# A change to a kernel

A Trainium2 kernel in raw Bass. Each change is traced through the code before it is run; then its result is given, and at the end why.

## The inputs

From the reference program:

~~~python
D_MODEL = 1024
BATCH = 1
SEQ = 256
DEPTH = 2
N_EVEN = (DEPTH + 1) // 2
N_ODD = DEPTH // 2
A_WIDTH = D_MODEL // 2
A_GROUP = 128
A_GROUPS = A_WIDTH // A_GROUP
A_CHUNK = 128
LN_EPS = 1e-5
B_WIDTH = D_MODEL // 2
B_HEAD = 64
B_HEADS = B_WIDTH // B_HEAD
LORA_W = 64
LORA_A = 64
LORA_G = 128
GN_EPS = 64e-5
SHIFT_W = 3 * B_WIDTH + LORA_W + LORA_A + LORA_G
EVEN_IN = 2 * A_WIDTH + SHIFT_W
C_HEAD = 64
C_HEADS = D_MODEL // C_HEAD
C_PATTERNS = ((128, 1), (512, 4), (2048, 16))
Q_BLOCK = 128
NEG_INF = -1e30
D_FF = 2816
CONV_WIDTH = 3
RMS_EPS = 1e-6
N_EVEN_2 = (DEPTH + 1) // 2
N_ODD_2 = DEPTH // 2
N_SUB = 3
FFN_RES = 0.5
D_FF_2 = ((8 * D_MODEL // 3 + 127) // 128) * 128
POOL_WINDOWS = (2, 4, 8, 16)
POOL_GROUPS = len(POOL_WINDOWS)
POOL_DIM = D_MODEL // 2
POOL_GROUP_DIM = POOL_DIM // POOL_GROUPS
D_SSM = D_MODEL
SSD_HEADDIM = 64
SSD_HEADS = D_SSM // SSD_HEADDIM
SSD_GROUPS = 2
D_STATE = 128
CONV_K = 4
CONV_DIM = D_SSM + 2 * SSD_GROUPS * D_STATE
def setup_inputs(seed=0):
    out = dict(first_inputs(seed))
    for name, value in second_inputs(seed + 1).items():
        if name != "x":
            out[name + "_2"] = value
    for name, value in third_inputs(seed + 2).items():
        if name != "x":
            out[name + "_3"] = value
    return out
def setup_inputs(seed=0):
    import zlib
    import numpy as np
    out = dict(_drawn_inputs(seed))
    spreads = {}
    factors = {'ev_ln_g': 5.213,
     'ev_ln_b': 4.75,
     'ev_b_s': 3.521,
     'ev_w2': 6.523,
     'ev_a0': 2.914,
     'ev_k_k': 8.0,
     'ev_k_a': 6.025,
     'ev_gn_g': 6.441,
     'ev_gn_b': 5.47,
     'od_norm': 8.0,
     'pool_scale_2': 5.388,
     'ssd_conv_b_2': 6.823,
     'ssd_d_2': 6.97,
     'ssd_norm_g_2': 3.486,
     'mla_q_norm_g_2': 8.0,
     'mla_kv_norm_g_2': 7.605,
     'gla_out_norm_3': 3.205,
     'conv_b_3': 4.033}
    for name, (base, spread) in spreads.items():
        noise = np.random.default_rng([zlib.crc32(name.encode()), seed]).standard_normal(out[name].shape)
        drawn = base * np.exp(spread * noise) if base else spread * noise
        out[name] = jnp.asarray(drawn.astype(out[name].dtype))
    for name, factor in factors.items():
        out[name] = (out[name] * factor).astype(out[name].dtype)
    return out
~~~

## The kernel

This version passes the check below. Parts that the changes do not touch are left out, as marked.

~~~python
from contextlib import ExitStack
import numpy as np
import concourse.bass as bass
from concourse import mybir
F32 = mybir.dt.float32
F32R = mybir.dt.float32r
I32 = mybir.dt.int32
ALU = mybir.AluOpType
ACT = mybir.ActivationFunctionType
P = 128
T = 256
NCH = T // P
D = 1024
KD = D // P
# ... lines 15 to 17 left out
UNIT = TILES * P
SLOTS = 3
HALF_E = float(np.exp(-0.5))
STREAM = [
# ... lines 22 to 28 left out
BASE = {}
UNITS = 0
for _n, _k, _c in STREAM:
    BASE[_n] = UNITS
# ... lines 33 to 57 left out
def shape_constants():
# ... lines 59 to 72 left out
    tt, kk = np.arange(T)[:, None], np.arange(T)[None, :]
# ... lines 74 to 99 left out
class Steps:
# ... lines 101 to 107 left out
    def at(self, name):
        return self.known[name] if self.known is not None else 1
def three_blocks(nc, dram, out, counts):
    S = Steps(counts)
    stack = ExitStack()
    with stack:
# ... lines 114 to 118 left out
        w_hi = sb("w_hi", [P, SLOTS, UNIT], F32R)
        w_lo = sb("w_lo", [P, SLOTS, UNIT], F32R)
# ... lines 121 to 144 left out
        with ExitStack() as over:
            p_hi = over.enter_context(nc.sbuf_tensor("p_hi", [P, KD, T], F32R))
            over.enter_context(nc.sbuf_tensor("below_a", [P, T], F32))
            a_hi = over.enter_context(nc.sbuf_tensor("a_hi", [P, 4, T], F32R))
            a_lo = over.enter_context(nc.sbuf_tensor("a_lo", [P, 4, T], F32R))
# ... lines 150 to 160 left out
        h_hi = sb("h_hi", [P, KD, T], F32R)
        h_lo = sb("h_lo", [P, KD, T], F32R)
        ps = [stack.enter_context(nc.psum_tensor(f"ps{i}", [P, 512], F32)) for i in range(8)]
        w_full = [sem(f"w_full{i}") for i in range(SLOTS)]
        hi_ready, unit_done = sem("hi_ready"), sem("unit_done")
        lo_ready = [sem(f"lo_ready{i}") for i in range(SLOTS)]
# ... lines 167 to 175 left out
        def after(name):
            return steps[name.split(":")[0]], S.at(name)
        def step(name):
            S.mark(name)
            return steps[name.split(":")[0]], 1
# ... lines 181 to 184 left out
        def V(name, j=0, n=1):
            return vec[:, VCOL[name] + j:VCOL[name] + j + n]
# ... lines 187 to 202 left out
        count = {n: c for n, _, c in STREAM}
# ... lines 204 to 210 left out
        def hi(act, n, i=0):
            if not isinstance(i, int) or n < UNITS:
                act.wait_ge(w_full[n % SLOTS], 16 * (n // SLOTS + 1) + i * 16)
                if n >= SLOTS:
                    act.wait_ge(unit_done, n - SLOTS + 1 + i * 3)
                act.activation(w_hi[:, n % SLOTS], ring[:, n % SLOTS], ACT.Copy).then_inc(hi_ready, 1)
        def lo(dve, n, i=0):
            if not isinstance(i, int) or n < UNITS:
                dve.wait_ge(hi_ready, n + 1 + i * 3)
                dve.tensor_tensor(w_lo[:, n % SLOTS], ring[:, n % SLOTS], w_hi[:, n % SLOTS],
                                  ALU.subtract).then_inc(lo_ready[n % SLOTS], 1)
        def lo_half(dve, n, half):
# ... lines 223 to 227 left out
            if half == 1:
                done.then_inc(lo_ready[n % SLOTS], 1)
        def product(pe, o, w, a_hi, a_lo, first, last, **kw):
            pe.matmul(o, w[0], a_hi, start=first, stop=False, **kw)
            pe.matmul(o, w[0], a_lo, start=False, stop=False, **kw)
            return pe.matmul(o, w[1], a_hi, start=False, stop=last, **kw)
        def a_unit(pe, n, bank, i=0, blocks=2, ks=KD, parts=None, mid=None):
            pe.wait_ge(lo_ready[n % SLOTS], n // SLOTS + 1 + i)
            s = n % SLOTS
            if parts:
                for k in range(ks):
                    pe.wait_ge(*after(f"act:{parts}.hi{k}"))
                    for b in range(2):
                        c, o = (2 * k + b) * P, ps[bank][:, b * T:(b + 1) * T]
                        pe.matmul(o, w_hi[:, s, c:c + P], h_hi[:, k], start=b == 0 and k == 0, stop=False,
                                  skip_group_check=True)
                        pe.matmul(o, w_lo[:, s, c:c + P], h_hi[:, k], start=False, stop=False, skip_group_check=True)
                for k in range(ks):
                    if k % 2 == 0:
                        pe.wait_ge(*after(f"dve:{parts}.lo{k // 2}"))
                    for b in range(2):
                        c, o = (2 * k + b) * P, ps[bank][:, b * T:(b + 1) * T]
                        done = pe.matmul(o, w_hi[:, s, c:c + P], h_lo[:, k], start=False, stop=b == 1 and k == ks - 1,
                                         skip_group_check=True)
# ... lines 252 to 258 left out
            done.then_inc(unit_done, 1)
        def a_unit_by_token(pe, n, bank):
            pe.wait_ge(lo_ready[n % SLOTS], n // SLOTS + 1)
# ... lines 262 to 270 left out
            done.then_inc(unit_done, 1)
        def down_block(b, far, banks=(2, 3, 4, 5)):
            return ps[6][:, 0:T] if far and b == 7 else ps[banks[b // 2]][:, (b % 2) * T:(b % 2 + 1) * T]
        def b_unit(pe, n, i, a_hi, a_lo, first, last, tag=None, far=False, banks=(2, 3, 4, 5)):
            pe.wait_ge(lo_ready[n % SLOTS], n // SLOTS + 1 + i)
# ... lines 276 to 280 left out
            for kk, b in tiles:
                c = (8 * kk + b) * P
                done = product(pe, down_block(b, far, banks), (w_hi[:, s, c:c + P], w_lo[:, s, c:c + P]), a_hi(kk), a_lo(kk),
                               first and kk == 0 and (b % 2 == 0 or far and b == 7), last and kk == 1 and b % 2 == 1,
                               skip_group_check=True)
                if tag and kk == 1 and b in ((1, 3, 5, 6) if far else (1, 3, 5)):
                    done.then_inc(*step(f"pe:{tag}.b{b // 2}"))
            done.then_inc(unit_done, 1)
        def norm_act(act, tag, src, kb, size, eps, ready, shift=None, dst=0, split=True, between=None):
# ... lines 290 to 308 left out
        def norm_act_parts(act, tag, kb, shift=None, dst=0):
# ... lines 310 to 317 left out
        def norm_pool(pool, tag):
            for q in range(3):
                pool.wait_ge(*after(f"act:{tag}.sq{q}"))
                pool.tensor_tensor(hf[:, 2 * q], hf[:, 2 * q], hf[:, 2 * q + 1],
                                   ALU.add).then_inc(*step(f"pool:{tag}.pair{q}"))
        def keep_warm(pe, n, bank=1):
# ... lines 324 to 358 left out
        def norm_dve(dve, tag, src, kb, gain, shift=None, dst=0, split=True, to=None):
# ... lines 360 to 364 left out
        def norm_dve_parts(dve, tag, src, kb, gain, shift=None, dst=0, split=True, to=None):
# ... lines 366 to 371 left out
            for q in range(kb // 2 if split else 0):
                dve.wait_ge(*after(f"act:{tag}.hi{2 * q + 1}"))
                k = dst + 2 * q
                if shift is None:
                    done = dve.tensor_tensor(h_lo[:, k:k + 2], hf[:, k:k + 2], h_hi[:, k:k + 2], ALU.subtract)
                else:
                    for j in range(2):
                        done = dve.scalar_tensor_tensor(out=h_lo[:, k + j], in0=hf[:, k + j], scalar=shift(k + j),
                                                        in1=h_hi[:, k + j], op0=ALU.add, op1=ALU.subtract)
                done.then_inc(*step(f"dve:{tag}.lo{q}"))
        DOWN_BANKS = {"dil": (2, 3, 0, 1), "mla": (2, 3, 0, 1)}
        def residual_dve(dve, tag, last_unit, factor=None, between=None):
            for q, (k, n) in enumerate(square_tiles(tag, KD)):
# ... lines 385 to 387 left out
                dve.wait_ge(*(after(f"pe:{tag}.b{q}") if q < 3 + far else (unit_done, last_unit + 1)))
                banks = DOWN_BANKS.get(tag, (2, 3, 4, 5))
                for b in range(k, k + n):
                    o = down_block(b, far, banks)
                    if factor is None and n == 1:
                        done = dve.tensor_tensor(x[:, b], o, x[:, b], ALU.add)
                    elif factor is not None:
                        done = dve.scalar_tensor_tensor(out=x[:, b], in0=o, scalar=factor(b), in1=x[:, b],
                                                        op0=ALU.mult, op1=ALU.add)
                if factor is None and n == 2:
                    done = dve.tensor_tensor(x[:, k:k + 2], ps[banks[q]][:].rearrange("p (a b) -> p a b", a=2),
                                             x[:, k:k + 2], ALU.add)
# ... lines 400 to 407 stand in the diff
                end = l == count[name] - 1
                b_unit(pe, BASE[name] + l, 0, lambda kk: e_hi[:, 2 * l + kk - KD] if far else h_hi[:, (2 * l + kk + shift) % KD],
                       lambda kk: e_lo[:, 2 * l + kk - KD] if far else h_lo[:, (2 * l + kk + shift) % KD],
                       l == 0, end, tag if end else None)
        def between_of(s):
            n = last_unit[s] + (1 if s.startswith("ffn") else 2)
            return n if n < UNITS else None
        def b_stage_act(act, name, owed=0):
            for l in range(count[name] - owed):
                hi(act, BASE[name] + l + SLOTS)
        def b_stage_dve(dve, name, owed=0):
            for l in range(count[name] - owed):
                lo(dve, BASE[name] + l + SLOTS)
        def groups(eng, name, first, number, body):
            b = BASE[name]
            peel = 3 if zbase[name] < 3 and first == 0 else 0
            for l in range(first, first + peel):
                body(b + l, 0)
            turns = (number - peel) // 3
            if turns > 1:
                with eng.Fori(0, turns, 1) as i:
                    for j in range(3):
                        body(b + first + peel + j, i)
                peel += 3 * turns
            for l in range(first + peel, first + number):
                body(b + l, 0)
        def a_stage_pe(pe, name, parts, ch, by_token=0, half_last=False, ks=KD, before={}):
# ... lines 435 to 443 left out
            for l in range(ch, ch + by_token):
# ... lines 445 to 448 left out
        def a_stage_act(act, name, off, ch, tok=None, by_token=0, half_last=False, behind={}):
            b = BASE[name]
            def one(n, i):
                act.wait_ge(unit_done, n + 1 + i * 3)
# ... lines 453 to 456 left out
            if half_last:
                n = b + ch - 1
                act.wait_ge(unit_done, n + 1)
# ... lines 460 to 462 left out
            for l in range(ch, ch + by_token):
                act.wait_ge(unit_done, b + l + 1)
# ... lines 465 to 469 left out
        def a_stage_dve(dve, name, ch=None, behind={}):
# ... lines 471 to 475 left out
            dve.wait_ge(z_free, zbase[name] + count[name])
        MODS = {"ffn0": 0, "ffn1": 1, "ffn2": 2, "ffn3": 3}
        FFN_TURNS = 9
# ... lines 479 to 481 left out
        def mod_dve(dve, f, j, i):
# ... lines 483 to 487 left out
            if j == 1:
                dve.wait_ge(m_done, 2 * FFN_TURNS * f + 2 + i * 2)
                dve.tensor_tensor(mod[:, bass.ds(36 * f + i * 4, 4)], m_sum[:],
                                  vec[:, bass.ds(VCOL["mod_b_2"] + 36 * f + i * 4, 4)], ALU.add).then_inc(m_part, 1)
# ... lines 492 to 528 left out
        def ffn_act(act, name):
            f = int(name[3:])
            conv = name in conv_ffns
            def up(m, n, i):
                e = m % 2
                act.wait_ge(unit_done, n + 1 + i * 3)
# ... lines 535 to 564 left out
        def ffn_dve(dve, name):
            f = int(name[3:])
            conv = name in conv_ffns
            def up(m, n, i):
                e = m % 2
                if conv:
# ... lines 571 to 573 left out
                    for half in range(2):
                        dve.scalar_tensor_tensor(out=acc[:, e, half, 1:T], in0=zs[:, e, half, 0:T - 1],
                                                 scalar=vat("fcw" + name[3:], 44 + 22 * half + m + i * 2),
                                                 in1=acc[:, e, half, 1:T], op0=ALU.mult,
                                                 op1=ALU.add).then_inc(taps_done, 1)
                    for half in range(2):
                        dve.wait_ge(taps_done, k + half + 1 + i * 8)
                        dve.scalar_tensor_tensor(out=acc[:, e, half, 2:T], in0=zs[:, e, half, 0:T - 2],
                                                 scalar=vat("fcw" + name[3:], 22 * half + m + i * 2),
                                                 in1=acc[:, e, half, 2:T], op0=ALU.mult,
                                                 op1=ALU.add).then_inc(taps_done, 1)
# ... lines 585 to 621 left out
        def ffn_pool_owed(pool, n):
            if n < UNITS:
                pool.wait_ge(lo_ready[(n - 1) % SLOTS], (n - 1) // SLOTS + 1)
                lo(pool, n)
        EB, EW = 5632, 9216
# ... lines 627 to 645 left out
        ev_ar = carve(EW, 4, NCH, 2, P)
        ev_be = carve(EW + 2048, 4, NCH, P)
        ev_ka = carve(EW + 3072, 4, NCH, P)
        ev_v = carve(EW + 4096, NCH, 512)
        ev_bk = carve(EW + 5120, 2, 512)
        ev_bonus = carve(EW + 10752, 4, T)
        ev_m4 = [carve(EW + 6656, 8, 4, P), carve(5120, 8, 4, P)]
        ev_xx = carve(1024, 16, 2, P)
        ev_mt = [carve(EW + 6144, 4, P), carve(EW + 11776, 4, P)]
        ev_y = hf[:].rearrange("p a b -> p (a b)").rearrange("p (m t) -> p m t", m=16)
        ev_r = carve(EW + 2048, 8, 64)
        ev_u = carve(EW + 2560, 8, 64)
        ev_o = carve(EW + 3072, 4, T)
        ev_z = carve(EW + 11776, 4, 64)
        hroot = sb("hroot", [P, 2, NCH * 8])
        ev_f = sb("ev_f", [P, 4])[:]
# ... lines 662 to 670 left out
        def bank(i, *shape):
            names = "abcde"[:len(shape)]
            return ps[i][:, 0:int(np.prod(shape))].rearrange(
                f"p ({' '.join(names)}) -> p {' '.join(names)}", **dict(zip(names[1:], shape[1:])))
        def by_block(ap, nb):
            return ap.unsqueeze(1).broadcast_to([P, nb, ap.shape[-1]])
        def by_token(ap, n):
            return ap.unsqueeze(len(ap.shape)).broadcast_to([*ap.shape, n])
        def ev_act_loads(act):
            s = load_sem("ev")
# ... lines 681 to 690 left out
            pool.wait_ge(load_sem("ev"), 96)
# ... lines 692 to 716 left out
                    pe.wait_ge(load_sem("ev"), 96)
# ... lines 718 to 756 left out
        def ev_pe(pe):
# ... lines 758 to 776 left out
            pe.wait_ge(*after("dve:ev.kk"))
# ... lines 778 to 791 left out
            pe.wait_ge(*after("dve:ev.kk"))
            pe.wait_ge(*after("act:gla.biasrow"))
            for m in range(16):
                c, h = m // 8, m % 8
                r = slice(64 * (h % 2), 64 * (h % 2) + 64)
# ... lines 797 to 799 left out
                ar = ev_ar[r, h // 2, c]
# ... lines 801 to 804 left out
            pe.wait_ge(*after("act:ev.bk"))
            pe.wait_ge(*after("dve:ev.ya"))
            for g in range(4):
                for q in range(4):
                    c, h = g // 2, 2 * q + g % 2
                    r = slice(64 * (h % 2), 64 * (h % 2) + 64)
# ... lines 811 to 816 stand in the diff
                    n = 4 * l + g
                    pe.wait_ge(*after(f"pool:ev.mt{n}"))
                    pe.wait_ge(*after(f"dve:ev.xx{l}_{g}"))
                    if n >= 2:
                        pe.wait_ge(*after(f"act:ev.y{n - 2}"))
                    w = P if l < 5 else 64
                    for q in range(4):
                        done = pe.matmul(bank(n % 2, 4, P)[:, q, 0:w], ev_mt[g % 2][:, q], ev_xx[:, 4 * g + q, 0, 0:w],
                                         start=True, stop=True)
                    done.then_inc(*step(f"pe:ev.y{n}"))
# ... lines 827 to 876 stand in the diff
                    done = pe.matmul(sums[:, 8 * c + 2 * b:8 * c + 2 * b + 2], hf[:, b, c * P:(c + 1) * P],
                                     blk64[:, 0:P:64], start=True, stop=True)
            done.then_inc(*step(f"pe:{tag}ss"))
        def head_over(pe, tag, first):
            pe.wait_ge(*after(f"dve:{tag}rs"))
            for h in range(8):
                for c in range(NCH):
                    done = pe.matmul(bank(first + h // 4, 2, T)[64 * (h % 2):64 * (h % 2) + 64, h // 2 % 2, c * P:(c + 1) * P],
                                     hroot[:, 1, 8 * c + h:8 * c + h + 1].broadcast_to([P, 64]), ident,
                                     start=True, stop=True)
            done.then_inc(*step(f"pe:{tag}over"))
# ... lines 888 to 899 stand in the diff
                        done = pe.matmul(o[0:64, q, 1, 64:P], ev_y[:, m, 0:64], ev_xx[:, m, 1, 64:P], start=True, stop=True)
                        continue
                    pe.matmul(o[:, q, 0], ev_xx[:, m, 1], ev_y[:, m], start=True, stop=True)
                    done = pe.matmul(o[:, q, 1], ev_y[:, m], ev_xx[:, m, 1], start=True, stop=True)
            done.then_inc(*step(f"pe:ev.xx{l}_{g}"))
        def ev_act_early(act):
            raw, pm = ev_raw, ev_pm
            for l in range(EV_UNITS):
                n = BASE["ev_in"] + l
                act.wait_ge(unit_done, n + 1)
# ... lines 910 to 926 left out
                if l == 6:
                    act.wait_ge(*after("dve:ev.kk0"))
                    act.wait_ge(unit_done, BASE["ev_in"] + 1)
# ... lines 930 to 950 left out
                if l == 10:
                    act.wait_ge(*after("pe:ev.f"))
                    act.activation(ev_f, ps[7][:, 0:4], ACT.Exp, scale=-HALF_E).then_inc(*step("act:ev.f"))
# ... lines 954 to 957 left out
        def ev_act(act):
# ... lines 959 to 972 left out
            act.activation(h_hi[:, 0:4], ev_ya, ACT.Copy).then_inc(*step("act:ev.yahi"))
# ... lines 974 to 977 left out
            for l in range(6):
                for g in range(4):
                    n = 4 * l + g
                    act.wait_ge(*after(f"pe:ev.y{n}"))
                    if l == 0 and g == 0:
                        act.wait_ge(*after("pe:ev.bonus"))
                        act.wait_ge(*after("dve:ev.kk"))
# ... lines 985 to 999 left out
        def ev_dve_early(dve):
            raw, pm = ev_raw, ev_pm
            for l in range(EV_UNITS):
                lo(dve, BASE["ev_in"] + l + SLOTS)
                if l == 2:
                    dve.wait_ge(*after("pe:ev.mean"))
                    dve.scalar_tensor_tensor(out=ev_xc, in0=by_block(ps[6][:, 0:T], 4), scalar=-1.0 / 512, in1=raw[:, 0:4],
                                             op0=ALU.mult, op1=ALU.add).then_inc(*step("dve:ev.xc"))
                if 3 <= l < 10:
                    for b in ORDER[2 * l - 6:2 * l - 4]:
                        dve.wait_ge(*after(f"act:ev.p{b}"))
                        dve.scalar_tensor_tensor(out=pm[:, b, 1:T], in0=raw[:, raw_of[b], 0:T - 1], scalar=V("ev_mu", b),
                                                 in1=pm[:, b, 1:T], op0=ALU.mult, op1=ALU.add).then_inc(*step(f"dve:ev.p{b}"))
# ... lines 1013 to 1021 left out
                if l == 6:
                    dve.wait_ge(*after("dve:ev.v1"))
                    for b in range(4):
                        done = dve.tensor_scalar(ev_xc[:, b], ev_xc[:, b], V("ev_ln_g", b), V("ev_ln_b", b), ALU.mult, ALU.add)
                    done.then_inc(*step("dve:ev.vn"))
                if l == 7:
                    dve.wait_ge(*after("act:ev.a"))
                    for b in range(4):
                        done = dve.tensor_scalar(hf[:, 4 + b], ev_a[:, b], V("ev_k_a", b), omka[:, b:b + 1], ALU.mult, ALU.add)
# ... lines 1031 to 1033 left out
                if l == 8:
# ... lines 1035 to 1038 left out
                    for b in range(4):
                        done = dve.scalar_tensor_tensor(out=hf[:, 4 + b], in0=pm[:, b], scalar=V("ev_r_k", b),
# ... lines 1041 to 1044 left out
                if l == 10:
# ... lines 1046 to 1048 left out
                    done.then_inc(*step("dve:ev.kk"))
                    dve.wait_ge(*after("dve:ev.kk"))
                    dve.tensor_tensor(ev_a, ev_a, ev_kk, ALU.mult).then_inc(*step("dve:ev.b"))
                    dve.wait_ge(*after("act:ev.e1"))
                    dve.wait_ge(*after("pe:ev.vT"))
                    r4 = pm[:, 0:4].rearrange("p b (c t) -> p b c t", c=2)
# ... lines 1055 to 1060 stand in the diff
            dve.wait_ge(*after("dve:ev.ar"))
            dve.wait_ge(*after("pe:ev.bonus"))
            for j in range(2):
                done = dve.tensor_tensor(ev_bonus[:, 2 * j:2 * j + 2], bank((2, 7)[j], 2, T), pm[:, 8 + 2 * j:10 + 2 * j],
                                         ALU.mult)
            done.then_inc(*step("dve:ev.bonus"))
# ... lines 1067 to 1072 left out
            for c in range(NCH):
                t = slice(c * P, (c + 1) * P)
# ... lines 1075 to 1077 left out
            dve.tensor_tensor(h_lo[:, 0:4], ev_ya, h_hi[:, 0:4], ALU.subtract).then_inc(*step("dve:ev.yalo"))
            for m in range(16):
                dve.wait_ge(*after(f"pe:ev.m4_{m}"))
                if m == 0:
                    dve.wait_ge(*after("dve:ev.yalo"))
# ... lines 1083 to 1085 left out
                dve.tensor_tensor(ev_m4[m // 8][:, m % 8].rearrange("p (f e) t -> p f e t", f=2),
                                  bank(6 + m % 2, 2, 2, P), tri2.unsqueeze(1).broadcast_to([P, 2, 2, P]), ALU.mult).then_inc(*step(f"dve:ev.m4_{m}"))
            for g in range(4):
                dve.wait_ge(*after(f"pe:ev.l{g}"))
                xg = ev_xx[:, 4 * g:4 * g + 4]
                lt = ev_m4[g // 2][:, g % 2:8:2, 3]
# ... lines 1092 to 1097 left out
                for e in range(2):
                    done = dve.tensor_tensor(xg[:, :, e], by_block(ident, 4), xg[:, :, e], ALU.subtract)
                done.then_inc(*step(f"dve:ev.xx0_{g}"))
            for l in range(6):
                for g in range(4):
                    dve.wait_ge(*after(f"pe:ev.xx{l}_{g}"))
# ... lines 1104 to 1131 stand in the diff
                                                in1=ev_o[:, 2 * j:2 * j + 2], op0=ALU.mult, op1=ALU.add)
            done.then_inc(*step("dve:ev.oc"))
            dve.wait_ge(*after("act:ev.oroot"))
            dve.reciprocal(hroot[:, 1], hroot[:, 0]).then_inc(*step("dve:ev.ors"))
            dve.wait_ge(*after("pe:ev.oover"))
            for j in range(2):
                s = slice(2 * j, 2 * j + 2)
                for b in (2 * j, 2 * j + 1):
                    done = dve.scalar_tensor_tensor(out=ev_oc[:, b], in0=ev_oc[:, b], scalar=V("ev_gn_g", b),
# ... lines 1141 to 1143 left out
                if j == 0:
                    dve.wait_ge(*after("dve:ev.shift"))
                dve.tensor_tensor(ev_oc[:, s], ev_oc[:, s], ev_bonus[:, s], ALU.add).then_inc(*step(f"dve:ev.ob{j}"))
                dve.wait_ge(*after(f"dve:ev.ob{j}"))
                dve.tensor_tensor(ev_yb[:, s], ev_oc[:, s], ev_g[:, s], ALU.mult).then_inc(*step(f"dve:ev.yb{j}"))
            for j in range(2):
                dve.wait_ge(*after(f"act:ev.ybhi{j}"))
                dve.tensor_tensor(h_lo[:, 4 + 2 * j:6 + 2 * j], ev_yb[:, 2 * j:2 * j + 2], h_hi[:, 4 + 2 * j:6 + 2 * j],
# ... lines 1152 to 1160 left out
        norm_of = {
            "ev": (lambda k: V("ev_norm", k), None, None),
            "ffn0": (lambda k: V("ff_norm0", k), None, None),
            "dil": (lambda k: V("od_norm", k), None, None),
            "ffn1": (lambda k: V("ff_norm1", k), None, None),
# ... lines 1166 to 1171 left out
            "gla": (lambda k: V("norm_mix_3", k), None, None),
            "ffn6": (lambda k: V("norm_ffn_3", k), None, None),
            "fin1": (lambda k: V("final_norm", k), None, None),
            "fin2": (lambda k: V("final_norm_g_2", k), None, None),
            "fin3": (lambda k: V("norm_final_3", k), None, None),
        }
        last_unit = dict(ffn_last)
        for a, b in (("ev", "ev_out"), ("dil", "od_out"), ("ssd", "ab_out"), ("mla", "mla_o"), ("gla", "mix_out")):
            if b in BASE:
                last_unit[a] = BASE[b] + count[b] - 1
        mixers = {
            "pe": {}, "act": {}, "dve": {}, "pool": {},
        }
        def source_ready(i):
            if i == 0:
                return lambda q: [(x_in, 16), (vec_in, 16), (const_in, 16)]
            p = STAGES[i - 1]
            return lambda q: [after(f"dve:{p}.h{(1, 3, 5, 6, 7)[q]}") if p.startswith("fin") else after(f"dve:{p}.res{q}")]
# ... lines 1190 to 1196 stand in the diff
            b_stage_act(act, "ev_out", owed=1)
        def ev_all_dve(dve):
            ev_dve_early(dve)
            ev_dve(dve)
            b_stage_dve(dve, "ev_out", owed=2)
        mixers["pe"]["ev"], mixers["act"]["ev"], mixers["dve"]["ev"], mixers["pool"]["ev"] = \
# ... lines 1203 to 1211 left out
        def att_pe_step(pe, a, k):
            t, n = a["tag"], a["heads"] // 2
            if k < n:
# ... lines 1215 to 1219 left out
                for j in range(last + 1):
                    for c in range(NCH):
                        for e, h in enumerate(pair):
                            q, key = terms[e][j]
                            done = pe.matmul(scores_of(a, h)[c], q[:, c * P:(c + 1) * P], key[:, 0:(c + 1) * P],
                                             start=j == 0 and c == 0, stop=j == last, skip_group_check=True)
# ... lines 1226 to 1360 left out
        def dil_act(act):
            b = BASE["qkv"]
            act.dma_start(dl_bias, dram["c_dil"]).then_inc(load_sem("dil"), 16)
            for l, (what, j) in enumerate(DIL_ORDER):
                if l in DIL_STEP:
                    att_act_step(act, dil, DIL_STEP[l])
                act.wait_ge(unit_done, b + l + 1)
# ... lines 1368 to 1414 left out
        def mla_pe(pe):
# ... lines 1416 to 1429 left out
            def values():
# ... lines 1431 to 1433 left out
                pe.wait_ge(lo_ready[n % SLOTS], n // SLOTS + 1)
# ... lines 1435 to 1444 left out
                done.then_inc(unit_done, 1)
# ... lines 1446 to 1475 left out
        def mla_act(act):
# ... lines 1477 to 1487 left out
            for l in range(13):
# ... lines 1489 to 1501 left out
                act.wait_ge(unit_done, b + l + 1)
# ... lines 1503 to 1532 left out
        def mla_dve(dve):
# ... lines 1534 to 1550 left out
            dve.tensor_scalar(ml_turn, ml_ang, float(1 / (2 * np.pi)), MAGIC, ALU.mult, ALU.add).then_inc(*step("dve:mla.t0"))
            dve.wait_ge(*after("dve:mla.t0"))
            dve.tensor_scalar(ml_turn, ml_turn, MAGIC, None, ALU.subtract).then_inc(*step("dve:mla.t1"))
            for j in range(3):
                dve.wait_ge(*after("dve:mla.t1" if j == 0 else f"dve:mla.a{j}"))
                dve.scalar_tensor_tensor(out=ml_ang, in0=ml_turn, scalar=-float(TWO_PI[j]), in1=ml_ang, op0=ALU.mult,
                                         op1=ALU.add).then_inc(*step(f"dve:mla.a{j + 1}"))
# ... lines 1558 to 1566 left out
            dve.tensor_scalar(ml_cos, ml_cos, -2.0, 1.0, ALU.mult, ALU.add).then_inc(*step("dve:mla.c1"))
# ... lines 1568 to 1580 left out
            dve.tensor_tensor(ml_in[:, 8], ml_in[:, 8], ml_t[:, 4], ALU.add).then_inc(*step("dve:mla.rope"))
# ... lines 1582 to 1613 left out
        def ssd_pool(pool):
# ... lines 1615 to 1630 left out
            for j in range(3):
# ... lines 1632 to 1634 left out
                if j == 1:
                    pool.wait_ge(*after("pool:ssd.gsq1"))
                    pool.tensor_tensor(hf[:, 0:2], hf[:, 0:2], hf[:, 2:4], ALU.add).then_inc(*step("pool:ssd.gs0"))
                if j == 2:
                    pool.wait_ge(*after("pool:ssd.gsq2"))
                    pool.tensor_tensor(hf[:, 4], hf[:, 4], hf[:, 5], ALU.add).then_inc(*step("pool:ssd.gs1"))
        SD_Y_BANK = (6, 7, 6, 7)
        def ssd_pe(pe):
# ... lines 1643 to 1691 left out
            def fill(n):
                for l, kk, b in queue[:n]:
                    u = BASE["ab_out"] + l
                    s, c = u % SLOTS, (8 * kk + b) * P
                    if kk == 0 and b == 0:
                        pe.wait_ge(lo_ready[s], u // SLOTS + 1)
# ... lines 1698 to 1701 left out
                    if kk == 1 and b == 7:
                        done.then_inc(unit_done, 1)
# ... lines 1704 to 1752 left out
            for c in range(NCH):
                pe.matmul(sums[:, 2 * c + 1:2 * c + 2], hf[:, 4, c * P:(c + 1) * P], ones[:, 0:1], start=False, stop=False,
                          skip_group_check=True)
# ... lines 1756 to 1771 left out
            for l in range(2, 6):
                pe.wait_ge(*after(f"dve:ssd.ylo{l - 2}"))
                far, end = l >= 4, l == 5
# ... lines 1775 to 1777 left out
        def ssd_act(act):
# ... lines 1779 to 1781 left out
            for l in range(count["ab_in"]):
# ... lines 1783 to 1790 left out
                act.wait_ge(unit_done, n + 1)
# ... lines 1792 to 1814 left out
                if l == 7:
                    act.wait_ge(z_free, zbase["ab_in"] + 7)
                    act.activation(sd_t1[0:16], sd_dt[0:16], ACT.Abs, bias=V("dt_bias_2")[0:16]).then_inc(*step("act:ssd.abs"))
                    act.wait_ge(*after("act:ssd.abs"))
                    act.activation(sd_t1[0:16], sd_t1[0:16], ACT.Exp, scale=-1.0)
                    act.activation(sd_ea[0:16], V("a_log_2")[0:16], ACT.Exp).then_inc(*step("act:ssd.exp"))
# ... lines 1821 to 1858 left out
        def ssd_dve(dve):
# ... lines 1860 to 1864 left out
            for l in range(count["ab_in"]):
# ... lines 1866 to 1873 left out
                if l == 11:
# ... lines 1875 to 1877 left out
                    dve.scalar_tensor_tensor(out=sd_dend, in0=sd_acs[:, 0], scalar=-1.0, in1=ps[7][:, 32:48], op0=ALU.mult,
                                             op1=ALU.add).then_inc(*step("dve:ssd.dend0"))
# ... lines 1880 to 1883 left out
                if l == 8:
# ... lines 1885 to 1889 left out
                    dve.tensor_tensor(sd_dt[0:16], sd_t1[0:16], sd_t2[0:16], ALU.add).then_inc(*step("dve:ssd.dt"))
# ... lines 1891 to 1906 left out
            dve.tensor_tensor(sd_xdec, sd_xdt[:, 0], by_token(sd_dend, 64), ALU.mult).then_inc(*step("dve:ssd.xdec"))
# ... lines 1908 to 1983 left out
        def gla_pool(pool):
            for h in range(4):
                pool.wait_ge(*after(f"act:gla.gsq{h}"))
                pool.tensor_tensor(hf[:, 2 * h], hf[:, 2 * h], hf[:, 2 * h + 1], ALU.add).then_inc(*step(f"pool:gla.gpair{h}"))
        def gla_pe(pe):
# ... lines 1989 to 2005 left out
            def inner():
# ... lines 2007 to 2016 left out
                done.then_inc(*step("pe:gla.at"))
# ... lines 2018 to 2077 left out
        def gla_act(act):
# ... lines 2079 to 2129 left out
            for l, (kind_, j) in enumerate(GL_ORDER):
# ... lines 2131 to 2134 left out
                act.wait_ge(unit_done, g + l + 1)
# ... lines 2136 to 2153 left out
        def gla_dve(dve):
# ... lines 2155 to 2160 left out
            def softplus():
                dve.wait_ge(*after("dve:gla.neg"))
                dve.wait_ge(*after("act:gla.ln"))
                dve.tensor_tensor(gl_sp, gl_sp, gl_tmp, ALU.add).then_inc(*step("dve:gla.sp"))
# ... lines 2165 to 2169 left out
            def masked():
                dve.wait_ge(*after("pe:gla.at"))
# ... lines 2172 to 2211 left out
            for q in range(4):
                dve.wait_ge(*(after(f"pe:gla.a.b{q}") if q < 3 else (unit_done, BASE["br_gla"] + 4)))
# ... lines 2214 to 2217 left out
            def last_low(q):
                s, p = slice(2 * q, 2 * q + 2), (2 * q + 4) % KD
                dve.wait_ge(*after(f"act:gla.mhi{q}"))
                dve.tensor_tensor(h_lo[:, p:p + 2], gl_mixed[:, s], h_hi[:, p:p + 2], ALU.subtract).then_inc(*step(f"dve:gla.mlo{q}"))
            for q in range(4):
                s = slice(2 * q, 2 * q + 2)
                dve.wait_ge(*(after(f"pe:gla.b.b{q}") if q < 3 else (unit_done, BASE["br_moba"] + 2)))
                dve.tensor_tensor(gl_gb[:, s], bank((0, 1, 6, 7)[q], 2, T), gl_gb[:, s], ALU.mult).then_inc(*step(f"dve:gla.mb{q}"))
                dve.wait_ge(*after(f"dve:gla.mb{q}"))
                dve.tensor_tensor(gl_mixed[:, s], gl_mixed[:, s], gl_gb[:, s], ALU.add).then_inc(*step(f"dve:gla.mx{q}"))
# ... lines 2228 to 2234 left out
        with nc.Block() as block:
            @block.sync
            def _(sp):
# ... lines 2238 to 2242 left out
                def units(n, end):
                    turns = (end - n) // 3
                    with sp.Fori(0, turns, 1) as i:
                        for j in range(3):
                            sp.wait_ge(lo_ready[(n + j) % SLOTS], (n + j) // SLOTS + i)
                            sp.dma_start(ring[:, (n + j) % SLOTS], dram["weights"][n + j + i * 3]).then_inc(
                                w_full[(n + j) % SLOTS], 16)
                    for m in range(n + 3 * turns, end):
                        sp.wait_ge(lo_ready[m % SLOTS], m // SLOTS)
# ... lines 2252 to 2255 left out
                at = SLOTS
                for s, f in MODS.items():
                    b = BASE[s]
                    if s in ("ffn0", "ffn3"):
                        units(at, b + 5)
                        at = b + 5
# ... lines 2262 to 2268 left out
                    with sp.Fori(0, FFN_TURNS - 1, 1) as i:
                        for j in range(3):
                            n = b + 11 + j
                            sp.wait_ge(lo_ready[n % SLOTS], n // SLOTS + i)
# ... lines 2273 to 2276 left out
                    at = b + 11 + 3 * (FFN_TURNS - 1)
# ... lines 2278 to 2313 left out
            def _(dve):
                dve.wait_ge(vec_in, 16)
                dve.tensor_scalar(omu[:], V("ev_mu", 0, 14), -1.0, 1.0, ALU.mult, ALU.add)
                dve.tensor_scalar(omka[:], V("ev_k_a", 0, 4), -1.0, 1.0, ALU.mult,
                                  ALU.add).then_inc(*step("dve:ev.omu"))
# ... lines 2319 to 2368 left out
def lay_out(a):
    at = {}
# ... lines 2371 to 2475 left out
~~~

## The check

Each version is built for the chip and then run in the instruction-level simulator with its race detector on. The run must end, and the outputs must be finite and agree with the reference within bounds. A version can fail by a data race, a semaphore race, a deadlock, NaN or inf, wrong values, a read of memory that it has not written, or a refusal by the build. The simulator fills memory that was never written with NaN and refuses most reads of bytes that still belong to an earlier tile.

## Change 1, to the kernel above

~~~diff
--- before.py
+++ after.py
@@ -400,8 +400,8 @@
                 done.then_inc(*step(f"dve:{tag}.res{q}"))
             if between is not None:
                 lo_half(dve, between, 1)
-        def b_stage_pe(pe, name, waits, tag, shift=0):
-            for l in range(count[name]):
+        def b_stage_pe(pe, name, waits, tag, shift=0, begin=0):
+            for l in range(begin, count[name]):
                 if waits[l]:
                     pe.wait_ge(*after(waits[l]))
                 far = 2 * l >= KD
@@ -811,6 +811,14 @@
                     done = pe.matmul(bank(g, 4, P)[:, q], ev_ar[r, h // 2, c, 1], ev_be[r, h // 2, c],
                                      start=True, stop=True)
                 done.then_inc(*step(f"pe:ev.l{g}"))
+            pe.wait_ge(*after("dve:ev.m4_15"))
+            for h in range(8):
+                done = pe.matmul(ps[6][:, 64 * h:64 * h + 64], ev_m4[0][:, h, 1], ev_v[:, 0, 64 * h:64 * h + 64],
+                                 start=h == 0, stop=h == 7, skip_group_check=True)
+            done.then_inc(*step("pe:ev.r0"))
+            for h in range(0, 8, 2):
+                pe.matmul(bank(7, 4, 64)[:, h // 2], ev_m4[1][:, h, 1], ev_v[:, 1, 64 * h:64 * h + 64], start=h == 0, stop=False,
+                          skip_group_check=True)
             pe.wait_ge(*after("act:ev.bk"))
             for l in range(6):
                 for g in range(4):
@@ -827,50 +835,84 @@
                     if g > 0:
                         ev_pe_update(pe, l, g - 1)
                 ev_pe_update(pe, l, 3)
-            for c in range(NCH):
-                m4 = ev_m4[c]
-                if c == 1:
-                    pe.wait_ge(*after("dve:ev.z"))
-                for h in range(8):
-                    r = slice(64 * (h % 2), 64 * (h % 2) + 64)
-                    o = ps[6 + h % 2][:, 64 * (h // 2):64 * (h // 2) + 64]
-                    done = pe.matmul(o, m4[:, h, 1], ev_v[:, c, 64 * h:64 * h + 64], start=True, stop=c == 0)
-                    if c == 1:
-                        done = pe.matmul(o, ev_ar[r, h // 2, 1, 1], ev_z[r, h // 2], start=False, stop=True)
-                done.then_inc(*step(f"pe:ev.r{c}"))
-                pe.wait_ge(*after(f"dve:ev.r{c}"))
-                if c == 0:
-                    for g in range(4):
-                        pe.wait_ge(*after(f"dve:ev.xx6_{g}"))
-                for h in range(8):
-                    done = pe.matmul(ps[3][:, 64 * h:64 * h + 64], ev_xx[:, 8 * c + 4 * (h % 2) + h // 2, 1], ev_r[:, h],
-                                     start=True, stop=True)
-                done.then_inc(*step(f"pe:ev.u{c}"))
-                pe.wait_ge(*after(f"dve:ev.u{c}"))
-                for h in range(8):
-                    r = slice(64 * (h % 2), 64 * (h % 2) + 64)
-                    o = bank(c, 4, P)[r, h // 2]
-                    if c == 1:
-                        pe.matmul(o, ev_z[r, h // 2], ev_ar[r, h // 2, 1, 0], start=True, stop=False)
-                    pe.matmul(o, ev_v[:, c, 64 * h:64 * h + 64], m4[:, h, 0], start=c == 0, stop=False)
-                    done = pe.matmul(o, ev_u[:, h], m4[:, h, 2], start=False, stop=True)
-                done.then_inc(*step(f"pe:ev.o{c}"))
-                if c == 0:
-                    for h in range(8):
-                        r = slice(64 * (h % 2), 64 * (h % 2) + 64)
-                        o = bank(2, 4, 64)[r, h // 2]
-                        pe.matmul(o, ev_bk[:, 0, 64 * h:64 * h + 64], ev_u[:, h], start=True, stop=False)
-                        done = pe.matmul(o, ev_bk[:, 1, 64 * h:64 * h + 64], ev_v[:, 0, 64 * h:64 * h + 64],
-                                         start=False, stop=True)
-                    done.then_inc(*step("pe:ev.z"))
+            for g in range(4):
+                pe.wait_ge(*after(f"dve:ev.xx6_{g}"))
+            pe.wait_ge(*after("dve:ev.r0"))
+            ev_pe_solve(pe, 0)
+            pe.wait_ge(*after("dve:ev.yalo"))
+            for h in range(8):
+                pe.matmul(bank(1, 4, 64)[ev_rows_of(h), h // 2], ev_bk[:, 1, 64 * h:64 * h + 64], ev_v[:, 0, 64 * h:64 * h + 64],
+                          start=h < 2, stop=False, skip_group_check=True)
+            for h in range(1, 8, 2):
+                pe.matmul(bank(6, 4, 64)[:, h // 2], ev_m4[1][:, h, 1], ev_v[:, 1, 64 * h:64 * h + 64], start=h == 1, stop=False,
+                          skip_group_check=True)
+            ev_out_part(pe, 0, 0, 2)
+            pe.wait_ge(*after("dve:ev.u0"))
+            for h in range(8):
+                done = pe.matmul(bank(1, 4, 64)[ev_rows_of(h), h // 2], ev_bk[:, 0, 64 * h:64 * h + 64], ev_u[:, h],
+                                 start=False, stop=h > 5, skip_group_check=True)
+            done.then_inc(*step("pe:ev.z"))
+            ev_out_part(pe, 0, 2, 4)
+            ev_pe_values(pe, 0, 0, True)
+            pe.wait_ge(*after("dve:ev.z"))
+            for h in range(8):
+                r = ev_rows_of(h)
+                done = pe.matmul(bank(7 - h % 2, 4, 64)[:, h // 2], ev_ar[r, h // 2, 1, 1], ev_z[r, h // 2], start=False,
+                                 stop=h > 5, skip_group_check=True)
+            done.then_inc(*step("pe:ev.r1"))
+            ev_out_part(pe, 0, 4, 6)
+            ev_pe_corrections(pe, 0, 0)
+            pe.wait_ge(*after("dve:ev.r1"))
+            pe.wait_ge(*after("dve:ev.u0"))
+            ev_pe_solve(pe, 1)
+            ev_out_part(pe, 0, 6, 8)
+            for h in range(8):
+                r = ev_rows_of(h)
+                pe.matmul(bank(7, 4, P)[r, h // 2], ev_z[r, h // 2], ev_ar[r, h // 2, 1, 0], start=h < 2, stop=False,
+                          skip_group_check=True)
+            ev_out_part(pe, 0, 8, 10)
+            ev_pe_values(pe, 1, 7, False)
+            pe.wait_ge(*after("dve:ev.u1"))
+            ev_pe_corrections(pe, 1, 7)
+            ev_out_part(pe, 0, 10, 16)
             pe.wait_ge(*after("dve:ev.o1"))
             for b in range(4):
                 done = pe.matmul(bank(6 + b // 2, 2, T)[:, b % 2], blk64, ev_o[:, b], start=True, stop=True)
             done.then_inc(*step("pe:ev.om"))
+            ev_out_part(pe, 1, 0, 7)
             pe.wait_ge(*after("act:ev.osq"))
             head_sums(pe, "ev.o", ps[0])
+            ev_out_part(pe, 1, 7, 10)
             pe.wait_ge(*after("dve:ev.oc"))
             head_over(pe, "ev.o", 6)
+            ev_out_part(pe, 1, 10, 16)
+        def ev_rows_of(h):
+            return slice(64 * (h % 2), 64 * (h % 2) + 64)
+        def ev_pe_solve(pe, c):
+            for h in range(8):
+                done = pe.matmul(ps[c][:, 64 * h:64 * h + 64], ev_xx[:, 8 * c + 4 * (h % 2) + h // 2, 1], ev_r[:, h],
+                                 start=True, stop=True)
+            done.then_inc(*step(f"pe:ev.u{c}"))
+        def ev_pe_values(pe, c, at, first):
+            for h in range(8):
+                pe.matmul(bank(at, 4, P)[ev_rows_of(h), h // 2], ev_v[:, c, 64 * h:64 * h + 64], ev_m4[c][:, h, 0],
+                          start=first and h < 2, stop=False, skip_group_check=True)
+        def ev_pe_corrections(pe, c, at):
+            for h in range(8):
+                done = pe.matmul(bank(at, 4, P)[ev_rows_of(h), h // 2], ev_u[:, h], ev_m4[c][:, h, 2], start=False, stop=h > 5,
+                                 skip_group_check=True)
+            done.then_inc(*step(f"pe:ev.o{c}"))
+        def ev_out_part(pe, l, first, end):
+            n = BASE["ev_out"] + l
+            s = n % SLOTS
+            if first == 0:
+                pe.wait_ge(lo_ready[s], n // SLOTS + 1)
+            for kk, b in [(i // 8, i % 8) for i in range(first, end)]:
+                c = (8 * kk + b) * P
+                done = product(pe, down_block(b, False), (w_hi[:, s, c:c + P], w_lo[:, s, c:c + P]), h_hi[:, 2 * l + kk],
+                               h_lo[:, 2 * l + kk], l == 0 and kk == 0 and b % 2 == 0, False, skip_group_check=True)
+            if end == 16:
+                done.then_inc(unit_done, 1)
         def head_sums(pe, tag, sums):
             for b in range(4):
                 for c in range(NCH):
@@ -888,12 +930,12 @@
         def ev_pe_update(pe, l, g):
             pe.wait_ge(*after(f"act:ev.y{4 * l + g}"))
             n = 4 * l + g
-            if n < 2:
+            if n == 1:
                 pe.wait_ge(*after("dve:ev.xx0_3"))
             for half in range(2):
                 if n >= 2:
                     pe.wait_ge(*after(f"dve:ev.xx{(n - 2) // 4 + 1}_{(n - 2) % 4}"))
-                o = bank(2 + 2 * (n % 2) + half, 2, 2, P)
+                o = bank(4 - 2 * (n % 2) + half, 2, 2, P)
                 for q in range(2):
                     m = 4 * g + 2 * half + q
                     if l == 5:
@@ -1055,6 +1097,9 @@
                     dve.tensor_tensor(ev_ar[:, :, :, 0], r4, ev_e1[:, :, :, 0], ALU.mult)
                     dve.tensor_tensor(ev_ar[:, :, :, 1], ev_kk.rearrange("p b (c t) -> p b c t", c=2), ev_e1[:, :, :, 1],
                                       ALU.mult).then_inc(*step("dve:ev.ar"))
+        def ev_dve_solved(dve, c):
+            dve.wait_ge(*after(f"pe:ev.u{c}"))
+            dve.tensor_scalar(ev_u.rearrange("p h v -> p (h v)"), ps[c][:], -1.0, None, ALU.mult).then_inc(*step(f"dve:ev.u{c}"))
         def ev_dve(dve):
             raw, pm = ev_raw, ev_pm
             dve.wait_ge(z_free, zbase["ev_in"] + EV_UNITS)
@@ -1104,28 +1149,30 @@
                     n = 4 * l + g
                     for half in range(2):
                         v = ev_xx[:, 4 * g + 2 * half:4 * g + 2 * half + 2]
-                        o = bank(2 + 2 * (n % 2) + half, 2, 2, P)
+                        o = bank(4 - 2 * (n % 2) + half, 2, 2, P)
                         if l == 5:
                             v, o = v[0:64, :, 1, 64:P], o[0:64, :, 1, 64:P]
                         done = dve.tensor_tensor(v, v, o, ALU.subtract)
                     done.then_inc(*step(f"dve:ev.xx{l + 1}_{g}"))
-            for b in range(4):
-                done = dve.tensor_scalar(ev_bonus[:, b], ev_bonus[:, b], V("ev_gn_b", b), None, ALU.add)
-            done.then_inc(*step("dve:ev.shift"))
-            for c in range(NCH):
-                dve.wait_ge(*after(f"pe:ev.r{c}"))
-                for e in range(2):
-                    done = dve.tensor_copy(ev_r[:, e:8:2], bank(6 + e, 4, 64))
-                done.then_inc(*step(f"dve:ev.r{c}"))
-                dve.wait_ge(*after(f"pe:ev.u{c}"))
-                dve.tensor_scalar(ev_u.rearrange("p h v -> p (h v)"), ps[3][:], -1.0, None,
-                                  ALU.mult).then_inc(*step(f"dve:ev.u{c}"))
-                dve.wait_ge(*after(f"pe:ev.o{c}"))
-                dve.tensor_copy(ev_o[:, :, c * P:(c + 1) * P], bank(c, 4, P)).then_inc(*step(f"dve:ev.o{c}"))
-                if c == 0:
-                    dve.wait_ge(*after("pe:ev.z"))
-                    dve.tensor_tensor(ev_z, bank(2, 4, 64), by_token(ev_f, 64),
-                                      ALU.mult).then_inc(*step("dve:ev.z"))
+                if l == 2:
+                    dve.wait_ge(*after("pe:ev.r0"))
+                    dve.tensor_copy(ev_r.rearrange("p h v -> p (h v)"), ps[6][:]).then_inc(*step("dve:ev.r0"))
+                if l == 3:
+                    for b in range(4):
+                        done = dve.tensor_scalar(ev_bonus[:, b], ev_bonus[:, b], V("ev_gn_b", b), None, ALU.add)
+                    done.then_inc(*step("dve:ev.shift"))
+            ev_dve_solved(dve, 0)
+            dve.wait_ge(*after("pe:ev.z"))
+            dve.tensor_tensor(ev_z, bank(1, 4, 64), by_token(ev_f, 64), ALU.mult).then_inc(*step("dve:ev.z"))
+            dve.wait_ge(*after("pe:ev.r1"))
+            for e in range(2):
+                done = dve.tensor_copy(ev_r[:, e:8:2], bank(7 - e, 4, 64))
+            done.then_inc(*step("dve:ev.r1"))
+            dve.wait_ge(*after("pe:ev.o0"))
+            dve.tensor_copy(ev_o[:, :, 0:P], bank(0, 4, P)).then_inc(*step("dve:ev.o0"))
+            ev_dve_solved(dve, 1)
+            dve.wait_ge(*after("pe:ev.o1"))
+            dve.tensor_copy(ev_o[:, :, P:T], bank(7, 4, P)).then_inc(*step("dve:ev.o1"))
             dve.wait_ge(*after("pe:ev.om"))
             for j in range(2):
                 done = dve.scalar_tensor_tensor(out=ev_oc[:, 2 * j:2 * j + 2], in0=bank(6 + j, 2, T), scalar=-1.0 / 64,
@@ -1190,7 +1237,7 @@
         def ev_all_pe(pe):
             ev_pe_early(pe)
             ev_pe(pe)
-            b_stage_pe(pe, "ev_out", ["dve:ev.yalo", None, "dve:ev.yblo0", "dve:ev.yblo1"], "ev")
+            b_stage_pe(pe, "ev_out", [None, None, "dve:ev.yblo0", "dve:ev.yblo1"], "ev", begin=2)
         def ev_all_act(act):
             ev_act_early(act)
             ev_act(act)
~~~

### Trace

1. Hunks in order.
 - `b_stage_pe` gains `begin=0`.
 - `ev_pe` computes r0 into bank 6 and half of r1 into bank 7 before the six-level loop.
 - The serial `for c in range(NCH)` tail becomes a straight sequence over banks 0, 1, 6, 7, interleaved with `ev_out` units 0 and 1 in banks 2 to 5. Five helpers are added.
 - `ev_pe_update` swaps banks (even n: 4, 5; odd n: 2, 3) and waits on `dve:ev.xx0_3` only for n == 1.
 - `ev_dve_solved` is added. The DVE subtract follows the bank swap, and the r0 copy and bonus shift move into levels 2 and 3. The DVE tail is reordered.
 - `ev_all_pe` starts the stage at unit 2.

2. Early r0: are its operands and bank ready? Bank 6 was last used by the m4 products, `bank(6 + m % 2, 2, 2, P)`. `pe.wait_ge(*after("dve:ev.m4_15"))` covers the DVE reads of m=14 (bank 6) and m=15 (bank 7), and the writes of both `ev_m4` halves. For `ev_v`, `act:ev.bk` and `dve:ev.ya` are awaited before the l loop, so the repeated `act:ev.bk` wait after r0 is redundant. The code that fills `ev_v` is left out. The DVE's own bonus read of bank 7 precedes its m4 steps and is covered by the same count.

3. Flags of r0. `start=h == 0` clears bank 6 on all quadrants, and h=1..7 write columns 64h on clear bits, so they overwrite. The Trainium skill's PSUM page gives this behaviour for groups on disjoint columns. The r1 half (h=0,2,4,6) fills columns 0..255 of bank 7 with start at h=0 only, and stays open through the loop. No printed loop line touches banks 6 or 7 except the DVE copy of bank 6.

4. The n == 0 update no longer waits on `dve:ev.xx0_3`. Does it meet an unread L? The l products lie in `bank(g, 4, P)`, banks 0 to 3.
 - n=0 now writes banks 4 and 5, outside that range.
 - n=1 writes banks 2 and 3 and waits on xx0_3, whose DVE read of bank 3 is the last.
 - y0 writes bank 0 after `dve:ev.xx0_0`; y1 writes bank 1 after `dve:ev.xx0_1`.
 - n=2 returns to banks 4 and 5 after `dve:ev.xx1_0`. n=23 is odd (2, 3); n=22 uses 4 and 5.
 
 The DVE formula `4 - 2 * (n % 2) + half` matches. Group 0's own `ev_xx` was already awaited by y0.

5. DVE at l == 2: `ev_r` is EW+2048..2560, on top of `ev_be` (EW+2048..3072). Could `ev_be` still be read? The PE reads it in the l products, issued before r0. Matmuls complete in order, and DVE waits on `pe:ev.r0`. No printed later reader of `ev_be` remains. The copy is flat, `ps[6]` column 64h to `ev_r[:, h]`, which agrees with the r0 layout; bank 6 was never split by parity this time. The shift at l == 3 works on `ev_bonus` EW+10752..11776. `ev_m4[0]` ends at EW+10752 and `ev_mt[1]` begins at EW+11776, so there is no overlap. Its input was written before many PE round trips awaited by DVE.

6. Tail, chunk 0. PE waits xx6_0..3 and `dve:ev.r0`, then `ev_pe_solve(pe, 0)` writes all of bank 0. Bank 0's last reader is ACT's y22, bank 1's is y23; `ev_pe_update` for n=22 and 23 waited on both. The z part enters bank 1 with `start=h < 2`: h=0 clears quadrants 0 and 1, h=1 clears 2 and 3. The odd half of r1 enters bank 6, released by `dve:ev.r0`. Then `dve:ev.u0` is awaited, which says both that bank 0 was read and that `ev_u` holds u0. The rest of z adds to bank 1, and `ev_pe_values(pe, 0, 0, True)` restarts bank 0 safely.

7. r1 completion: `bank(7 - h % 2, 4, 64)` gives even h bank 7, odd h bank 6, the same as the halves begun earlier, with start False. The two 64-row tiles of `ev_ar[r..]`/`ev_z[r..]` thus go to different banks, so the PSUM page's warning on different row tiles does not bite. `ev_z` lies over `ev_mt[1]`; all y products that read it precede `pe:ev.z`. DVE copies `ev_r[:, e:8:2]` from `bank(7 - e, 4, 64)`: e=0 from 7, e=1 from 6, which agrees. The overwritten r0 was consumed before `pe:ev.u0`, which DVE awaited.

8. Chunk 1. `ev_pe_solve(pe, 1)` writes bank 1 after `dve:ev.r1`, a count past `dve:ev.z`, so bank 1 was read. The z·ar product starts bank 7 after `dve:ev.r1`. Its row tiles write different partition halves (rows r), hence different quadrants, so the two need no ordering. `ev_pe_values(pe, 1, 7, False)` and the corrections accumulate. In columns 128q of each half, h=0 and h=1 clear, later h write on clear bits, then values add. Is u0 overwritten too soon? DVE waits `pe:ev.o0` and `pe:ev.u1` before `ev_dve_solved(dve, 1)`, and both readers of u0 (z, o0) precede. u1 is awaited before corrections(1).

9. Deadlock check on the two queues. PE: r0, loop, u0, z, r1, o0, u1, o1, om. DVE: loop with r0, u0, z, r1, o0, u1, o1, then om. PE waits in turn on r0, u0, z, r1, u1, o1. Each DVE item needs only an earlier PE item. At l == 2, DVE needs `pe:ev.r0`, issued before the loop after `dve:ev.m4_15`, which precedes the xx0 steps. No cycle appears.

10. `ev_out` parts: units 0 and 1, 16 tiles each, cut 0-2, 2-4, 4-6, 6-8, 8-10, 10-16 and 0-7, 7-10, 10-16, without gap. Bank is 2 + b//2, free after xx6. Start holds at l=0, kk=0, even b; the odd b finds clear bits. Operands `h_hi[:, 0:4]` and `h_lo[:, 0:4]` are ready by `dve:ev.yalo`, whose instruction itself reads `h_hi`; the yb halves use 4:8. Weights: the `lo` loop in `ev_dve_early` goes SLOTS units beyond each `ev_in` unit, so the first `ev_out` units are split before `ev_dve` if the stream puts `ev_out` next (list left out). `unit_done` is raised once per unit at `end == 16`, in order. A slot is reused only behind that count.

11. Stage remainder: `begin=2` keeps `l == 0` false, so the partial sums are not cleared; `waits[2]` and `waits[3]` are the yb steps, and the last unit still stops and signals. In between, om uses banks 6 and 7 after `dve:ev.o1` (both read). `head_sums` uses bank 0 after `act:ev.osq`, past the o0 copy. `head_over` uses 6 and 7 after `dve:ev.oc`. Banks 2 to 5 are not written by these.

12. Operand legality: the DVE copies and the multiply by `ev_f` take one PSUM input each; every matmul output stays within 512 columns. Helpers are nested names resolved at call time. All awaited step names are still marked.

13. Weighing: no fault was found in the printed lines. The riskiest new access is the bank 0 restart by `ev_pe_values(pe, 0, 0, True)` over the solve result, closed by `pe.wait_ge(*after("dve:ev.u0"))`; next is `ev_r` over `ev_be`, closed by DVE's `pe:ev.r0` wait. What remains is unseen: the ACT lines and the stream list. The forecast is a pass.

Verdict before the run: it passes the check (chance of passing: 86 in 100).

### Result

The version passed the check. It also gave the right result on a Trainium2 chip.

## Why change 1 passed

A near version failed with a data race:

~~~text
PsumBankConflict: PSUM bank conflict (core 0): PE WRITE(ps7) and the earlier PE WRITE(ps7) both use PSUM bank 7, partitions 0-31, and nothing orders them: the earlier instruction is PE instruction #1030 and engine PE is only synchronized with PE instructions through #1015. PSUM collision: two Tensor Engine matmuls from different row tiles (stationary operands at SBUF partitions 0 and 64, tiling mode 64x128) write the same PSUM bank quadrant (partitions 0-127 and 0-127) without ordering. The PE array runs different row tiles of one tiling mode concurrently; on trn2 this is NRT error 1004 (PSUM_COLLISION) at 4 or more fp32 columns per matmul and silently wrong sums at 1-2 columns.
[cut]
~~~

From that version to this one (the hunks that bear on the fault; 4 others are left out):

~~~diff
--- before.py
+++ after.py
@@ -843,4 +844,7 @@
                 pe.matmul(bank(1, 4, 64)[ev_rows_of(h), h // 2], ev_bk[:, 1, 64 * h:64 * h + 64], ev_v[:, 0, 64 * h:64 * h + 64],
                           start=h < 2, stop=False, skip_group_check=True)
+            for h in range(1, 8, 2):
+                pe.matmul(bank(6, 4, 64)[:, h // 2], ev_m4[1][:, h, 1], ev_v[:, 1, 64 * h:64 * h + 64], start=h == 1, stop=False,
+                          skip_group_check=True)
             ev_out_part(pe, 0, 0, 2)
             pe.wait_ge(*after("dve:ev.u0"))
@@ -850,13 +854,13 @@
             done.then_inc(*step("pe:ev.z"))
             ev_out_part(pe, 0, 2, 4)
-            ev_pe_values(pe, 0, 6, True)
+            ev_pe_values(pe, 0, 0, True)
             pe.wait_ge(*after("dve:ev.z"))
             for h in range(8):
                 r = ev_rows_of(h)
-                done = pe.matmul(ps[7][:, 64 * h:64 * h + 64], ev_ar[r, h // 2, 1, 1], ev_z[r, h // 2], start=False, stop=h == 7,
-                                 skip_group_check=True)
+                done = pe.matmul(bank(7 - h % 2, 4, 64)[:, h // 2], ev_ar[r, h // 2, 1, 1], ev_z[r, h // 2], start=False,
+                                 stop=h > 5, skip_group_check=True)
             done.then_inc(*step("pe:ev.r1"))
             ev_out_part(pe, 0, 4, 6)
-            ev_pe_corrections(pe, 0, 6)
+            ev_pe_corrections(pe, 0, 0)
             pe.wait_ge(*after("dve:ev.r1"))
             pe.wait_ge(*after("dve:ev.u0"))
@@ -1096,5 +1100,5 @@
         def ev_dve_solved(dve, c):
             dve.wait_ge(*after(f"pe:ev.u{c}"))
-            dve.tensor_scalar(ev_u.rearrange("p h v -> p (h v)"), ps[0][:], -1.0, None, ALU.mult).then_inc(*step(f"dve:ev.u{c}"))
+            dve.tensor_scalar(ev_u.rearrange("p h v -> p (h v)"), ps[c][:], -1.0, None, ALU.mult).then_inc(*step(f"dve:ev.u{c}"))
         def ev_dve(dve):
             raw, pm = ev_raw, ev_pm
~~~

The place most easily broken is the r1 product. Its operands `ev_ar[r, h // 2, 1, 1]` and `ev_z[r, h // 2]` start at partition 0 for even h and at 64 for odd h, so neighbouring matmuls run in different row tiles. Each writes all 128 output partitions.

`bank(7 - h % 2, 4, 64)[:, h // 2]` keeps them apart: even h in bank 7, odd h in bank 6. The near version wrote both to `ps[7][:, 64 * h:64 * h + 64]`. Its message names two PE writes of ps7 from "stationary operands at SBUF partitions 0 and 64, tiling mode 64x128", which fits that loop; the source line is not printed, so the pair is likely h=0 and h=1.

The rule stands in the message and in the PSUM page: different row tiles of one tiling mode must not write one bank and quadrant concurrently, and issue order does not prevent it.

The rest of this version agrees with the split: the odd half of r1 starts in bank 6, chunk 0's output goes to bank 0, chunk 1's to bank 7, and the DVE copies `bank(7 - e, 4, 64)`. The later `ev_z` by `ev_ar` product does share bank 7, but its row tiles write partitions 0-63 and 64-127, which are different quadrants.

The trace in hindsight. The forecast was right. Step 7 decided it: it names the row tiles, the two banks and the matching DVE copy; step 8 rightly clears the later shared bank 7 by quadrants. Step 9 is sound too: `dve:ev.m4_15` comes before the xx0 steps in the DVE queue, so PE's wait before r0 needs no DVE item that itself waits on `pe:ev.r0`. Step 10's weight readiness and stream order, and step 2's filling of `ev_v`, rested on left-out lines; the simulator pass supports both, and the chip gave the right result. Step 13 ranks the bank 0 restart as riskiest, while the near version broke at r1.

To carry over. To carry over: when PE products of one tiling mode whose stationary operands start at partitions 0 and 64 are moved or merged into one PSUM bank, check that the two row tiles write different banks or different 32-partition quadrants, or that a PE wait that covers the earlier product, or an explicit drain, orders them; program order on PE does not separate them.
